# A change to a kernel

A Trainium2 kernel in raw Bass. Each change is traced through the code before it is run; then its result is given, and at the end why.

## The inputs

From the reference program:

~~~python
D_MODEL = 1024
BATCH = 1
SEQ = 256
DEPTH = 2
DEC_BATCH = 8
DEC_SEQ = 4
PAST_LEN = 2048
PAGE_SIZE = 128
D_MIX = D_MODEL
D_RET = D_MIX // 2
D_CONV = D_MIX - D_RET
N_RET_HEADS = 4
HEAD_DK = D_RET // N_RET_HEADS
HEAD_DV = D_RET // N_RET_HEADS
RET_CHUNK = 128
ROPE_BASE = 10000.0
CONV_WIDTH = 31
N_EXPERTS = 16
N_GROUPS = 4
EXPERTS_PER_GROUP = N_EXPERTS // N_GROUPS
TOP_K = 2
D_FF_EXPERT = D_MODEL
MOE_BLOCK = 128
N_MOD = 6
EPS = 1e-6
D_IN = 4 * D_RET + 2 * D_CONV
kernel_name = "hybrid_retention_conformer_grouped_moe_step"
_drawn_inputs = setup_inputs
def setup_inputs(seed: int = 0) -> dict:
    key = jax.random.key(seed)
    ks = jax.random.split(key, 24)
    L, D, E, F = DEPTH, D_MODEL, N_EXPERTS, D_FF_EXPERT
    def nrm(k, shape, s):
        return jax.random.normal(k, shape, jnp.float32) * s
    return {
        "x_prompt": nrm(ks[0], (BATCH, SEQ, D), 1.0),
        "x_sample": nrm(ks[1], (DEC_BATCH, DEC_SEQ, D), 1.0),
        "state_ret": nrm(ks[2], (L, DEC_BATCH, N_RET_HEADS, HEAD_DK, HEAD_DV), 0.5),
        "state_conv": nrm(ks[3], (L, DEC_BATCH, CONV_WIDTH - 1, D_CONV), 0.5),
        "c_prompt": nrm(ks[4], (BATCH, D), 1.0),
        "c_sample": nrm(ks[5], (DEC_BATCH, D), 1.0),
        "w_mod": nrm(ks[6], (L, D, N_MOD * D), 0.5 * D ** -0.5),
        "b_mod": nrm(ks[7], (L, N_MOD * D), 0.02),
        "g_mix_norm": 1.0 + nrm(ks[8], (L, D), 0.02),
        "w_in": nrm(ks[9], (L, D, D_IN), D ** -0.5),
        "w_conv": nrm(ks[10], (L, CONV_WIDTH, D_CONV), CONV_WIDTH ** -0.5),
        "b_conv": nrm(ks[11], (L, D_CONV), 0.02),
        "g_conv_ln": 1.0 + nrm(ks[12], (L, D_CONV), 0.02),
        "b_conv_ln": nrm(ks[13], (L, D_CONV), 0.02),
        "g_ret_gn": 1.0 + nrm(ks[14], (L, D_RET), 0.02),
        "w_out": nrm(ks[15], (L, D_MIX, D), D_MIX ** -0.5),
        "g_ffn_norm": 1.0 + nrm(ks[16], (L, D), 0.02),
        "w_router": nrm(ks[17], (D, E), D ** -0.5),
        "b_router": nrm(ks[18], (E,), 0.01),
        "w_exp_gate": nrm(ks[19], (L, E, D, F), D ** -0.5),
        "w_exp_up": nrm(ks[20], (L, E, D, F), D ** -0.5),
        "w_exp_down": nrm(ks[21], (L, E, F, D), F ** -0.5),
        "g_final": 1.0 + nrm(ks[22], (D,), 0.02),
    }
def setup_inputs(seed=0):
    import zlib
    import numpy as np
    out = dict(_drawn_inputs(seed))
    spreads = {}
    factors = {'g_conv_ln': 3.086,
     'b_conv_ln': 3.09,
     'g_ret_gn': 4.585,
     'g_final': 7.989,
     'b_router': 2.68}
    for name, (base, spread) in spreads.items():
        noise = np.random.default_rng([zlib.crc32(name.encode()), seed]).standard_normal(out[name].shape)
        drawn = base * np.exp(spread * noise) if base else spread * noise
        out[name] = __import__('jax').numpy.asarray(drawn.astype(out[name].dtype))
    for name, factor in factors.items():
        out[name] = (out[name] * factor).astype(out[name].dtype)
    return out
~~~

## The kernel

This version passes the check below. Parts that the changes do not touch are left out, as marked.

~~~python
import math
from contextlib import ExitStack
import numpy as np
import concourse.bass as bass
from concourse import mybir
L, D, SEQ, B, T_DEC = 2, 1024, 256, 8, 4
NS = B * T_DEC
T = SEQ + NS
P = 128
KC = D // P
TILES = [(0, P), (P, P), (2 * P, NS)]
H, DH = 4, 128
D_RET, D_CONV = 512, 512
CT = D_CONV // P
TAPS, HIST = 31, 30
PAST = 2048
E, GROUPS, EPG = 16, 4, 4
BLK = 64
MAXSUB = -(-T // BLK)
MAXBLK = E + (2 * T) // BLK
NC = 1 + B
NMOD = 6
EPS = 1e-6
NSLOT = 12
UK = 2
UQ = KC // UK
FRING = HIST + SEQ
SRING = HIST + T_DEC
R_GMIX, R_GFFN, R_BMOD, R_BCONV, R_GCLN, R_BCLN, R_GRET, R_GFIN, NROWS = 0, 8, 16, 64, 68, 72, 76, 80, 88
M_SH1, M_SC1, M_GT1, M_SH2, M_SC2, M_GT2 = 0, 8, 16, 24, 32, 40
NMB = NMOD * KC
LG = [math.log(1.0 - 2.0 ** (-5.0 - h)) for h in range(H)]
CDEC_P = [math.exp(P * g) for g in LG]
CDEC_S = [math.exp(T_DEC * g) for g in LG]
CONST = [("ident", 128), ("tri", 128), ("ones", 128), ("fold", 2 * NC), ("decay", 4 * 128), ("sdecay", 4 * NS),
# ... lines 36 to 41 left out
NCONST = _o
# ... lines 43 to 86 left out
class Chain:
    def __init__(self, eng, sem):
        self.eng, self.sem, self.n = eng, sem, 0
    def link(self, ins):
        ins.then_inc(self.sem, 1)
        self.n += 1
        self.eng.wait_ge(self.sem, self.n)
def hybrid_step_kernel(nc, x_prompt, x_sample, state_ret, state_conv, c_prompt, c_sample, w_mod, b_mod, g_mix_norm,
# ... lines 95 to 98 left out
    ALU, ACT, AX = mybir.AluOpType, mybir.ActivationFunctionType, mybir.AxisListType
    ctx = ExitStack()
    with ctx:
        def sb(name, shape, dt=f32):
            return ctx.enter_context(nc.sbuf_tensor(name, shape, dt))
# ... lines 104 to 111 left out
        vec = sb("vec", [P, NROWS])
        wc = sb("wc", [P, TAPS * CT])
# ... lines 114 to 117 left out
        stat = sb("stat", [P, 2, T])
# ... lines 119 to 124 left out
        ARENA = 14976
        arena = sb("arena", [P, ARENA])
        ps = ctx.enter_context(nc.psum_tensor("ps", [P, 8, 512], f32))
        def C(name):
            o, w = COFF[name]
            return cst[:, o:o + w]
# ... lines 131 to 133 left out
        def cut(phase, *dims):
            n = int(np.prod(dims))
            o = used.get(phase, 0)
            used[phase] = o + n
            assert o + n <= ARENA, (phase, o + n)
            v = arena[:, o:o + n]
            if len(dims) == 2:
                v = v.rearrange("p (a b) -> p a b", a=dims[0])
            elif len(dims) == 3:
                v = v.rearrange("p (a b c) -> p a b c", a=dims[0], b=dims[1])
            return v
# ... lines 145 to 152 left out
        fullv = full[:, 0:CT * (FRING + B * SRING)].rearrange("p (c w) -> p c w", c=CT)
        cT = cut("mix", CT, T)
# ... lines 155 to 195 left out
        HEAD_BANK, SUM_BANK, VAR_BANK, OUT_BANK = (4, 5, 2, 0), (3, 7, 4, 5), (1, 2, 0, 3), (7, 4, 5, 6)
        STATE_BANKS = ((0, 1), (2, 3))
        STATE_ORDER = (2, 3, 0, 1)
        PAIR_BANKS = ((6, 7), (0, 5), (1, 4), (0, 5))
        CHUNKS = [c for j in range(4) for c in (j, 4 + j)]
        def sem(name):
            return ctx.enter_context(nc.semaphore(name))
# ... lines 203 to 213 left out
        names = """var_ready rstd_ready vectors_ready next_sq h_ready cb_trans cb_copied pad_ready
        inproj_done z_sig a_ready proj_copied conv_ready sconv_ready a_trans atok_copied atok_stored hist_stored rot_ready
        qd_ready ln_sum ln_centered ln_sq ln_var ln_scaled ln_sig mix_conv score_done sc_ready v_trans v_copied
        k_trans kd_ready g_sig st_done s1_copied sf_ready sf_stored Sa_loaded Sb_loaded vmask_ready snew_done
        snew_ready states_stored Sa_stored o_done o_copied gn_sum gn_centered gn_sq gn_var gn_mixed outproj_done x_mid
        norm2_sq norm2_sum h2_ready h2_trans h2_copied logits_done lg_ready ex_ready m_ready pos_done route_ready
        dchain pchain sel0_ready g0_done x0_copied gt0_done sel_ready gathered xrow_copied xg_trans xg_copied
        gate_done up_done sig_done gated h_act trans_done hT_copied selw_ready selT_done selT_copied
        down_done y_copied bchain comb_done0 comb_done1 comb_done2 comb_done3 comb_used0 comb_used1 comb_used2 comb_used3
        mod2_done mod2_evac mod2_fold mod2_added last_comb x_end""".split()
        S = {n: sem(n) for n in names}
        nums = [layer_done.num] + [S[n].num for n in names]
        assert nums == list(range(nums[0], nums[0] + len(nums)))
        layer_sems = range(nums[0], nums[-1] + 1)
        V = type("Signals", (), S)
# ... lines 229 to 232 left out
        SETUP_USES = L * 3 * UQ // NSLOT
        PRE = [3 if s < UQ else 2 for s in range(NSLOT)]
        LOADS = [p + E for p in PRE]
        FREE0 = 1
        def unit_uses(s, l, k, blocks):
            return l * PRE[s] + blocks + (SETUP_USES + k + FREE0)
        @block.sync
        def _(sp):
# ... lines 241 to 243 left out
            exp_v = [w.rearrange("l e (q k p) c -> (l e) q p k c", q=UQ, p=P) for w in (w_exp_gate, w_exp_up, w_exp_down)]
            for row, n, src in ((R_GMIX, 8, g_mix_norm), (R_GFFN, 8, g_ffn_norm), (R_BMOD, NMB, b_mod), (R_BCONV, 4, b_conv),
                                (R_GCLN, 4, g_conv_ln), (R_BCLN, 4, b_conv_ln), (R_GRET, 4, g_ret_gn)):
                sp.dma_start(vrows[row:row + n, :, :], src.rearrange("l (r p) -> r l p", p=P)).then_inc(in_rows, 16)
            for l in range(L):
                sp.dma_start(vrows[R_GFIN:R_GFIN + 8, l, :], g_final.rearrange("(r p) -> r p", p=P)).then_inc(in_rows, 16)
            sp.dma_start(wcrows[0:TAPS * CT, :, :], w_conv.rearrange("l t (c p) -> (t c) l p", p=P)).then_inc(in_rows, 16)
            with sp.Fori(0, L) as l:
                for j in range(3):
# ... lines 253 to 260 left out
            with sp.Fori(0, L) as l:
                b0 = sp.snap(blk)
                for j, slab in enumerate((2, 0, 1)):
                    for q in range(UQ):
                        s = j * UQ + q
# ... lines 266 to 300 left out
        def _(pe):
            def mm(out, lhsT, rhs, start, stop):
                return nc.tensor.matmul(out, lhsT, rhs, start=start, stop=stop, skip_group_check=True)
            def tr(out, in_, n):
                return nc.tensor.transpose(out, in_, ident[0:n, 0:n])
# ... lines 306 to 313 left out
            for l in range(L):
                tr(ps[:, 0, l * P:l * P + NROWS], vrows[0:NROWS, l, :], NROWS)
                last = tr(ps[:, 1, l * P:l * P + TAPS * CT], wcrows[0:TAPS * CT, l, :], TAPS * CT)
            last.then_inc(rows_trans, 1)
            pe.wait_ge(in_x, 48)
            for k in range(KC):
# ... lines 320 to 323 left out
                last.then_inc(x_trans, 1)
            def feature_sum(bank, src, n, width=T, arrived=None):
                for k in range(n):
                    if arrived:
                        pe.wait_ge(arrived, k + 1)
                    last = mm(ps[:, bank, 0:width], ones, src[:, k, :], k == 0, k == n - 1)
                return last
            pe.wait_ge(x_copied, KC + 1)
            feature_sum(6, big, KC).then_inc(x_summed, 1)
            pe.wait_ge(cond_ready, 1)
            pe.wait_ge(rows_copied, 2)
            pe.sem_inc(fold_done, 3)
            def mod_slab(bank, j, loads):
                for q in range(UQ):
                    s = j * UQ + q
                    pe.wait_ge(loaded[s], loads(s))
                    for kk in range(UK):
                        for nh in range(2):
                            t = 32 * (kk * 2 + nh)
                            last = mm(ps[t:t + 32, bank, :], condT[:, q * UK + kk, :], ring[:, s, kk, nh * 512:nh * 512 + 512],
                                      q == 0, q == UQ - 1)
                    last.then_inc(freed[s], 1)
            def mod_folds(bank, c0, src):
                for m in range(4):
                    last = mm(ps[:, bank, c0 + m * 2 * NC:c0 + (m + 1) * 2 * NC], src[:, m * P:(m + 1) * P], C("fold"), True, True)
                return last
            with pe.Fori(0, L) as r:
                for j in range(3):
                    pe.wait_ge(mod_evac, r * 3 + j + 1)
                    mod_slab(j, j, lambda s: r * 16 + 16)
                    pe.drain().then_inc(mod_done, 1)
                    pe.wait_ge(mod_evac, r * 3 + j + 4)
                    pe.wait_ge(mod_added, r * 3 + j + 1)
                    mod_folds(3 + j, 0, modS[:, j, :]).then_inc(fold_done, 1)
            pe.wait_ge(mod_added, 3 + 3 * L)
            pe.wait_ge(x_copied, KC)
            pe.wait_ge(in_wr, 32)
            with pe.Fori(0, L) as l:
                pe.wait_ge(cb_loaded, l * 16 + 16)
                for ct in range(CT):
                    for r in range(2):
                        last = tr(ps[:, 4 + ct // 2, (ct % 2) * 240 + r * 120:(ct % 2) * 240 + r * 120 + 120],
                                  cbt[0:120, r, ct * P:(ct + 1) * P], 120)
                    last.then_inc(V.cb_trans, 1)
                pe.wait_ge(V.h_ready, 1)
                n = 0
                for j, cols in enumerate(([0, 4, 1, 5, 2, 6, 3, 7], range(8), range(8))):
                    for q in range(UQ):
                        s = j * UQ + q
                        pe.wait_ge(loaded[s], l * (16 * LOADS[s]) + 16 * (SETUP_USES + 1))
                    for m in cols:
                        if n >= 4:
                            if n - 4 >= 8:
                                pe.wait_ge(V.proj_copied, n - 4 - 8 + 1)
                            elif n % 2 == 0:
                                pe.wait_ge(V.a_ready, (n - 4) // 2 + 1)
                            else:
                                pe.wait_ge(V.z_sig, (n - 4) // 2 + 1)
                        for k in range(KC):
                            last = mm(ps[:, n % 4, 0:T], ring[:, j * UQ + k // UK, k % UK, m * P:(m + 1) * P], hT[:, k, :],
                                      k == 0, k == KC - 1)
                            if m == cols[-1] and k % UK == UK - 1 and k < KC - 1:
                                last.then_inc(freed[j * UQ + k // UK], 1)
                            if n in (8, 16) and k == 0:
                                last.then_inc(freed[j * UQ - 1], 1)
                        last.then_inc(V.inproj_done, 1)
                        n += 1
                    if j == 1:
                        pe.wait_ge(V.a_ready, 4)
                        pe.wait_ge(V.cb_copied, 4)
                        for ct in range(CT):
                            tr(ps[0:HIST, 4, ct * P:(ct + 1) * P], fullv[:, ct, FRING - HIST:FRING], P)
                        for ct in range(CT):
                            last = tr(ps[0:NS, 5, ct * P:(ct + 1) * P], rtmp[:, ct, :], P)
                        last.then_inc(V.a_trans, 1)
                for t, bank in enumerate((3, 7, 2)):
                    t0, m = TILES[t]
                    pe.wait_ge(V.proj_copied, 16)
                    for h in range(H):
                        last = tr(ps[0:m, bank, h * P:(h + 1) * P], proj[:, 8 + h, t0:t0 + m], P)
                        if t == 0 and h == 0:
                            last.then_inc(freed[3 * UQ - 1], 1)
                    last.then_inc(V.v_trans, 1)
                pe.wait_ge(V.conv_ready, 1)
                pe.wait_ge(V.sconv_ready, 1)
                feature_sum(1, cT, CT).then_inc(V.ln_sum, 1)
                pe.wait_ge(V.rot_ready, 1)
                pe.wait_ge(V.atok_copied, 2)
                for c in range(2):
                    for h in range(H):
                        last = mm(ps[:, 4 + c, h * P:(h + 1) * P], proj[:, 4 + h, c * P:(c + 1) * P], proj[:, h, c * P:(c + 1) * P],
                                  True, True)
                    last.then_inc(V.score_done, 1)
                for h in range(H):
                    last = mm(ps[0:NS, 0, h * NS:(h + 1) * NS], proj[:, 4 + h, SEQ:T], proj[:, h, SEQ:T], True, True)
                last.then_inc(V.score_done, 1)
                mod_slab(6, 0, lambda s: l * (16 * LOADS[s]) + 16 * (SETUP_USES + 2))
                pe.drain().then_inc(V.mod2_done, 1)
                pe.wait_ge(V.v_copied, 3)
                for t, bank in enumerate((2, 7, 0)):
                    if t == 2:
                        pe.wait_ge(V.sc_ready, 3)
                    t0, m = TILES[t]
                    for h in range(H):
                        last = tr(ps[0:m, bank, h * P:(h + 1) * P], proj[:, 4 + h, t0:t0 + m], P)
                    last.then_inc(V.k_trans, 1)
                for c, bank in enumerate((3, 7)):
                    pe.wait_ge(V.kd_ready, c + 1)
                    for h in range(H):
                        last = mm(ps[:, bank, h * P:(h + 1) * P], kd[:, c, h * P:(h + 1) * P], vt[:, c, h * P:(h + 1) * P], True, True)
                    last.then_inc(V.st_done, 1)
                pe.wait_ge(V.ln_sq, 1)
                feature_sum(1, lnsq, CT).then_inc(V.ln_var, 1)
                pe.wait_ge(V.mod2_evac, 1)
                mod_slab(6, 1, lambda s: l * (16 * LOADS[s]) + 16 * (SETUP_USES + 2))
                pe.drain().then_inc(V.mod2_done, 1)
                pe.wait_ge(V.kd_ready, 3)
                pe.wait_ge(V.s1_copied, 1)
                pe.wait_ge(V.qd_ready, 1)
                def head_output(h):
                    bank = HEAD_BANK[h]
                    hp = slice(h * P, (h + 1) * P)
                    mm(ps[:, bank, 0:P], vt[:, 0, hp], sc[:, 0, hp], True, False)
                    mm(ps[:, bank, P:2 * P], vt[:, 1, hp], sc[:, 1, hp], False, False)
                    mm(ps[:, bank, P:2 * P], s1[:, hp], qd[:, h, 0:P], False, False)
                    mm(ps[:, bank, SEQ:T], vt[0:NS, 2, hp], scs[0:NS, h * NS:(h + 1) * NS], False, False)
                    pe.wait_ge(V.Sa_loaded if h < 2 else V.Sb_loaded, 32)
                    for b in range(B):
                        last = mm(ps[:, bank, SEQ + b * T_DEC:SEQ + (b + 1) * T_DEC], S_h[h][:, b * P:(b + 1) * P],
                                  qd[:, h, P + b * T_DEC:P + (b + 1) * T_DEC], False, b == B - 1)
                    last.then_inc(V.o_done, 1)
                def head_states(i):
                    hp = slice(STATE_ORDER[i] * P, (STATE_ORDER[i] + 1) * P)
                    pe.wait_ge(V.vmask_ready, i + 1)
                    if i >= 2:
                        pe.wait_ge(V.snew_ready, i - 1)
                    for g in range(2):
                        last = mm(ps[:, STATE_BANKS[i % 2][g], :], kd[0:NS, 2, hp], vmasks[i % 2][0:NS, g * 512:(g + 1) * 512],
                                  True, True)
                    last.then_inc(V.snew_done, 1)
                def head_sum(h):
                    pe.wait_ge(V.o_copied, h + 1)
                    mm(ps[:, SUM_BANK[h], 0:T], ones, oS[:, h, :], True, True).then_inc(V.gn_sum, 1)
                def head_squares(h):
                    pe.wait_ge(V.gn_sq, h + 1)
                    if h == 0:
                        pe.wait_ge(V.var_ready, 2)
                    elif h < 3:
                        pe.wait_ge(V.o_copied, h + 2)
                    mm(ps[:, VAR_BANK[h], 0:T], ones, gn_sq[:, h, :], True, True).then_inc(V.gn_var, 1)
                def out_block(m, ks):
                    for k in ks:
                        last = mm(ps[:, OUT_BANK[m % 4], 0:T], ring[:, k // UK, k % UK, m * P:(m + 1) * P], hT[:, k, :],
                                  k == KC // 2, k == KC // 2 - 1)
                    return last
                CONV_K, RET_K = range(KC // 2, KC), range(0, KC // 2)
# ... lines 480 to 518 left out
                pe.wait_ge(V.x_mid, 5)
                feature_sum(7, sq2, KC, arrived=V.norm2_sq).then_inc(V.norm2_sum, 1)
                head_states(0)
                head_states(1)
# ... lines 523 to 525 left out
                pe.wait_ge(V.h2_ready, 1)
                for t, (t0, m) in enumerate(TILES):
                    for k in range(KC):
                        last = mm(ps[0:m, 4, t * E:(t + 1) * E], hT[:, k, t0:t0 + m], wr[:, k, :], k == 0, k == KC - 1)
                last.then_inc(V.logits_done, 1)
                n = 0
                pe.wait_ge(V.snew_ready, 2)
                for t, (t0, m) in enumerate(TILES):
                    for hf in range(2):
                        if n >= 4:
# ... lines 536 to 546 left out
                M = rt[:, 10, :]
                for t in range(3):
                    for u in range(t + 1):
                        mm(ps[:, 5, t * E:(t + 1) * E], C("tri") if u == t else ones, M[:, u * E:(u + 1) * E], u == 0, u == t)
                for u in range(3):
                    last = mm(ps[:, 5, 3 * E:4 * E], ones, M[:, u * E:(u + 1) * E], u == 0, u == 2)
                last.then_inc(V.pos_done, 1)
                pe.wait_ge(V.h2_copied, 6)
                def gather():
                    for t, (t0, m) in enumerate(TILES):
                        for nh in range(2):
                            last = mm(ps[nh * 64:nh * 64 + 64, 1, :], sel[0:m, t, :], h2tok[0:m, t, nh * 512:nh * 512 + 512],
                                      t == 0, t == 2)
                    return last
                def transposes(bank, src):
                    for j in range(4):
                        last = tr(ps[:, bank, j * P:(j + 1) * P], src[:, j * P:(j + 1) * P], P)
                    return last
                def chunk(src, k):
                    return src[:, (k % 4) * P + (k // 4) * BLK:(k % 4) * P + (k // 4) * BLK + BLK]
                def half_products(bank, src, s, k):
                    for nh in range(2):
                        last = mm(ps[nh * 64:nh * 64 + 64, bank, :], chunk(src, k), ring[:, s, k % UK, nh * 512:nh * 512 + 512],
                                  k == 0, k == KC - 1)
                    return last
                def combine(j):
                    for hf in range(2):
                        last = mm(ps[:, PAIR_BANKS[j][hf], 0:T], ysb[hf * 64:hf * 64 + 64, j * P:(j + 1) * P],
                                  selT[hf * 64:hf * 64 + 64, :], True, True)
                    return last
# ... lines 577 to 583 left out
                with pe.Fori(0, E) as e:
                    nsub = pe.value_load(nsubi[0:1, bass.ds(e, 1)], min_val=1, max_val=MAXSUB)
                    with pe.Fori(0, nsub):
                        pe.reg_add(nn, nn, 1)
                        def unit(s):
                            pe.wait_ge(loaded[s], l * (16 * LOADS[s]) + e * 16 + 16 * (SETUP_USES + PRE[s] + 1))
# ... lines 590 to 622 left out
                        pe.wait_ge(V.selw_ready, nn)
                        for t, (t0, m) in enumerate(TILES):
                            last = tr(ps[:, 6, t0:t0 + m], selw[0:m, t, :], m)
                        last.then_inc(V.selT_done, 1)
# ... lines 627 to 662 left out
        def _(act):
            def a(out, in_, f=ACT.Copy, **kw):
                return nc.scalar.activation(out, in_, f, **kw)
            def root(buf):
                a(buf, buf, ACT.Sqrt).then_inc(V.rstd_ready, 1)
# ... lines 668 to 691 left out
            with act.Fori(0, L) as l:
                act.wait_ge(V.pad_ready, 1)
                for ct in range(CT):
                    act.wait_ge(V.cb_trans, ct // 2 * 2 + 2)
                    a(fullv[:, ct, FRING:].rearrange("p (b w) -> p b w", b=B)[:, :, 0:HIST],
                      ps[:, 4 + ct // 2, (ct % 2) * 240:(ct % 2) * 240 + 240].rearrange("p (b w) -> p b w", b=B)) \
                        .then_inc(V.cb_copied, 1)
                act.wait_ge(V.var_ready, 1)
                root(stat[:, 1, :])
                for i in range(4):
                    act.wait_ge(V.inproj_done, 2 * i + 2)
                    if i >= 2:
                        act.wait_ge(V.a_ready, i - 1)
                    a(zsig[:, i % 2, :], ps[:, (2 * i + 1) % 4, 0:T], ACT.Sigmoid).then_inc(V.z_sig, 1)
                for n in range(16):
                    act.wait_ge(V.inproj_done, 8 + n + 1)
                    a(proj[:, n, :], ps[:, n % 4, 0:T]).then_inc(V.proj_copied, 1)
                    if n == 11:
                        act.wait_ge(V.a_trans, 1)
                        a(atok[0:HIST, 0, :], ps[0:HIST, 4, :]).then_inc(V.atok_copied, 1)
                        a(atok[0:NS, 1, :], ps[0:NS, 5, :]).then_inc(V.atok_copied, 1)
                for t, bank in enumerate((3, 7, 2)):
                    m = TILES[t][1]
                    act.wait_ge(V.v_trans, t + 1)
                    a(vt[0:m, t, :], ps[0:m, bank, :]).then_inc(V.v_copied, 1)
                act.wait_ge(V.sconv_ready, 1)
                act.wait_ge(V.mod2_done, 1)
                a(modM[:, 0, :], ps[:, 6, :]).then_inc(V.mod2_evac, 1)
                act.wait_ge(V.inproj_done, 24)
                act.wait_ge(V.ln_centered, 1)
                a(lnsq, cT, ACT.Square).then_inc(V.ln_sq, 1)
                act.wait_ge(V.proj_copied, 16)
                a(gsig, proj[:, 12:16, :], ACT.Sigmoid).then_inc(V.g_sig, 1)
                act.wait_ge(V.st_done, 1)
                act.wait_ge(V.cb_trans, CT)
                a(s1, ps[:, 3, :]).then_inc(V.s1_copied, 1)
                def copy_head(h):
                    act.wait_ge(V.o_done, h + 1)
                    a(oS[:, h, :], ps[:, HEAD_BANK[h], 0:T]).then_inc(V.o_copied, 1)
                def square_head(h):
                    act.wait_ge(V.gn_centered, h + 1)
                    a(gn_sq[:, h, :], oS[:, h, :], ACT.Square).then_inc(V.gn_sq, 1)
                def root_head(h):
                    act.wait_ge(V.var_ready, 3 + h)
                    root(gn_rstd[:, h, :])
# ... lines 737 to 740 left out
                act.wait_ge(V.var_ready, 2)
                root(stat[:, 1, :])
                copy_head(0)
                act.wait_ge(V.ln_scaled, 1)
                act.wait_ge(V.ln_var, 1)
                for ct in range(CT):
                    last = a(lnsq[:, ct, :], cT[:, ct, :], ACT.Sigmoid, scale=vec[:, R_GCLN + ct:R_GCLN + ct + 1],
                             bias=vec[:, R_BCLN + ct:R_BCLN + ct + 1])
                last.then_inc(V.ln_sig, 1)
                copy_head(1)
# ... lines 751 to 762 left out
                act.wait_ge(V.var_ready, 3 + H)
                root(stat[:, 1, :])
                act.wait_ge(V.mod2_done, 3)
                a(kd[:, 0, :], ps[:, 6, :]).then_inc(V.mod2_evac, 1)
                act.wait_ge(V.lg_ready, 1)
                a(rt[:, 1, :], rt[:, 0, :], ACT.Exp).then_inc(V.ex_ready, 1)
                n = 0
                for t, (t0, m) in enumerate(TILES):
                    for hf in range(2):
                        act.wait_ge(V.h2_trans, n + 1)
# ... lines 773 to 792 left out
                act.wait_ge(V.Sa_stored, 32)
                for i, c in enumerate(CHUNKS):
                    act.wait_ge(V.x_end, i + 1)
                    a(big[:, c, :], xT[:, c, :], ACT.Square).then_inc(V.next_sq, 1)
                act.drain().then_inc(layer_done, 1)
                act.wait_ge(layer_open, l + 1)
            act.wait_ge(fin_rs, 2)
            a(stat[:, 1, :], stat[:, 1, :], ACT.Sqrt).then_inc(fin_rs, 1)
            n = 0
            for t, (t0, m) in enumerate(TILES):
                for hf in range(2):
                    act.wait_ge(fin_tr, n + 1)
# ... lines 805 to 807 left out
        def _(dve):
            v = nc.vector
            def bc(ap2, n):
                return ap2.unsqueeze(1).to_broadcast([ap2.shape[0], n, ap2.shape[1]])
            def bl(ap2, n):
                return ap2.unsqueeze(2).to_broadcast([ap2.shape[0], ap2.shape[1], n])
# ... lines 814 to 817 left out
            v.tensor_copy(vecT[:, :, :], ps[:, 0, 0:L * P].rearrange("p (l r) -> p l r", l=L)[:, :, 0:NROWS]).then_inc(rows_copied, 1)
            v.tensor_copy(wcT[:, :, :], ps[:, 1, 0:L * P].rearrange("p (l r) -> p l r", l=L)[:, :, 0:TAPS * CT]).then_inc(rows_copied, 1)
            dve.wait_ge(rows_copied, 2)
            dve.sem_inc(mod_added, 3)
# ... lines 822 to 831 left out
            def inverse_var(ch, dst, src, n):
                ch.link(v.tensor_scalar(dst, src, 1.0 / n, EPS, ALU.mult, ALU.add))
                v.reciprocal(dst, dst).then_inc(V.var_ready, 1)
            def modulated(ch, bank, sh, sca, nth, done):
                inverse_var(ch, stat[:, 1, :], ps[:, bank, 0:T], D)
                dve.wait_ge(V.rstd_ready, nth)
                ch.link(v.tensor_tensor(hT[:, :, :], xT[:, :, :], bc(stat[:, 1, :], KC), ALU.mult))
                smp = hT[:, :, SEQ:T].rearrange("p k (b t) -> p k b t", b=B)
                ch.link(v.tensor_tensor(smp, smp, mod[:, sca:sca + KC, 1:NC].unsqueeze(3).to_broadcast([P, KC, B, T_DEC]), ALU.mult))
                v.tensor_tensor(smp, smp, mod[:, sh:sh + KC, 1:NC].unsqueeze(3).to_broadcast([P, KC, B, T_DEC]), ALU.add)
                for k in range(KC):
                    last = v.tensor_scalar(hT[:, k, 0:SEQ], hT[:, k, 0:SEQ], mod[:, sca + k, 0:1], mod[:, sh + k, 0:1],
                                           ALU.mult, ALU.add)
                last.then_inc(done, 1)
            def add_gated(ch, bank_of, gt, arrived, done):
                for m in range(KC):
                    dve.wait_ge(arrived, m + 1)
                    src = ps[:, bank_of(m), :]
                    v.tensor_tensor(rtmp[:, m, :].rearrange("p (b t) -> p b t", b=B), src[:, SEQ:T].rearrange("p (b t) -> p b t", b=B),
                                    bl(mod[:, gt + m, 1:NC], T_DEC), ALU.mult).then_inc(V.dchain, 1)
                    ch.n += 1
                    v.scalar_tensor_tensor(xT[:, m, 0:SEQ], src[:, 0:SEQ], mod[:, gt + m, 0:1], xT[:, m, 0:SEQ],
                                           ALU.mult, ALU.add)
                    dve.wait_ge(V.dchain, ch.n)
                    v.tensor_tensor(xT[:, m, SEQ:T], xT[:, m, SEQ:T], rtmp[:, m, :], ALU.add).then_inc(done, 1)
            with dve.Fori(0, L) as l:
                ch = Chain(dve, V.dchain)
                v.tensor_copy(vec[:, :], vecT[:, bass.ds(l, 1), :].rearrange("p a r -> p (a r)"))
                v.tensor_copy(wc[:, :], wcT[:, bass.ds(l, 1), :].rearrange("p a r -> p (a r)"))
                v.memset(fullv[:, :, 0:HIST], 0.0).then_inc(V.pad_ready, 1)
                ch.link(v.tensor_copy(mod[:, 0:NMB // 2, :], modT[:, bass.ds(l, 1), :, :].rearrange("p a m c -> p (a m) c")))
                def add_mod_bias(bank, c0, j):
                    o = mod[:, j * KC:(j + 1) * KC, :].rearrange("p (n m) c -> p n m c", n=2)
                    bm = vec[:, R_BMOD + j * KC:R_BMOD + (j + 1) * KC].rearrange("p (n m) -> p n m", n=2)
                    src = ps[:, bank, c0:c0 + 8 * NC].rearrange("p (m n c) -> p n m c", m=4, n=2)
                    return v.tensor_tensor(o, src, bm.unsqueeze(3).to_broadcast([P, 2, 4, NC]), ALU.add)
                def scale_to_gain(sca, gain):
                    return v.scalar_tensor_tensor(mod[:, sca:sca + KC, :], mod[:, sca:sca + KC, :], 1.0,
                                                  bl(vec[:, gain:gain + KC], NC), ALU.add, ALU.mult)
                ch.link(scale_to_gain(M_SC1, R_GMIX))
                dve.sem_inc(V.vectors_ready, 1)
                dve.wait_ge(x_summed, l + 1)
                modulated(ch, 6, M_SH1, M_SC1, 1, V.h_ready)
                for i in range(4):
                    dve.wait_ge(V.z_sig, i + 1)
                    src = ps[:, (2 * i) % 4, :]
                    dve.wait_ge(V.inproj_done, 2 * i + 1)
                    v.tensor_tensor(fullv[:, i, HIST:FRING], src[:, 0:SEQ], zsig[:, i % 2, 0:SEQ], ALU.mult)
                    v.tensor_tensor(rtmp[:, i, :], src[:, SEQ:T], zsig[:, i % 2, SEQ:T], ALU.mult)
                    v.tensor_tensor(fullv[:, i, FRING:].rearrange("p (b w) -> p b w", b=B)[:, :, HIST:],
                                    src[:, SEQ:T].rearrange("p (b t) -> p b t", b=B),
                                    zsig[:, i % 2, SEQ:T].rearrange("p (b t) -> p b t", b=B), ALU.mult).then_inc(V.a_ready, 1)
                dve.wait_ge(V.a_ready, 4)
                base = ch.n
                for tap in range(TAPS):
                    for ct in range(CT):
                        wcol = wc[:, tap * CT + ct:tap * CT + ct + 1]
                        src = fullv[:, ct, tap:tap + SEQ]
                        if tap == 0:
                            ins = v.tensor_scalar(cT[:, ct, 0:SEQ], src, wcol, vec[:, R_BCONV + ct:R_BCONV + ct + 1], ALU.mult, ALU.add)
                        else:
                            dve.wait_ge(V.dchain, ch.n - CT + 1)
                            ins = v.scalar_tensor_tensor(cT[:, ct, 0:SEQ], src, wcol, cT[:, ct, 0:SEQ], ALU.mult, ALU.add)
                        ins.then_inc(V.dchain, 1)
                        ch.n += 1
                dve.wait_ge(V.dchain, ch.n)
                dve.sem_inc(V.conv_ready, 1)
                dve.wait_ge(V.proj_copied, 8)
                for c in range(2):
                    qk = proj[:, c * H:(c + 1) * H, :]
                    v.tensor_tensor(rot[0:64, :, :], qk[64:128], bc(C("sin")[64:128], H), ALU.mult)
                    ch.link(v.tensor_tensor(rot[64:128, :, :], qk[0:64], bc(C("sin")[0:64], H), ALU.mult))
                    ch.link(v.tensor_tensor(qk, qk, bc(C("cos"), H), ALU.mult))
                    last = v.tensor_tensor(qk, qk, rot, ALU.add)
                    if c == 0:
                        ch.link(last)
                last.then_inc(V.rot_ready, 1)
                dve.wait_ge(V.rot_ready, 1)
                v.tensor_tensor(qd, proj[:, 0:4, P:T], C("qdec").rearrange("p (h t) -> p h t", h=H), ALU.mult).then_inc(V.qd_ready, 1)
                dve.wait_ge(V.ln_sum, 1)
                ch.link(v.tensor_scalar(stat[:, 0, :], ps[:, 1, 0:T], 1.0 / D_CONV, None, ALU.mult))
                v.tensor_tensor(cT, cT, bc(stat[:, 0, :], CT), ALU.subtract).then_inc(V.ln_centered, 1)
                dve.wait_ge(V.atok_stored, 16)
                dve.wait_ge(V.hist_stored, 16 * (1 + B))
                for c in range(2):
                    dve.wait_ge(V.score_done, c + 1)
                    v.tensor_tensor(sc[:, c, :], ps[:, 4 + c, :], C("decay"), ALU.mult).then_inc(V.sc_ready, 1)
                dve.wait_ge(V.score_done, 3)
                v.tensor_tensor(scs[0:NS, :], ps[0:NS, 0, 0:H * NS], C("sdecay")[0:NS], ALU.mult).then_inc(V.sc_ready, 1)
                for t, bank in enumerate((2, 7, 0)):
                    m = TILES[t][1]
                    dve.wait_ge(V.k_trans, t + 1)
                    v.tensor_tensor(kd[0:m, t, :].rearrange("p (h d) -> p h d", h=H), ps[0:m, bank, :].rearrange("p (h d) -> p h d", h=H),
                                    bl(C("kdec")[0:m, t * H:(t + 1) * H], P), ALU.mult).then_inc(V.kd_ready, 1)
                dve.wait_ge(V.g_sig, 1)
                for h in range(H):
                    last = v.scalar_tensor_tensor(proj[:, 12 + h, :], proj[:, 12 + h, :], vec[:, R_GRET + h:R_GRET + h + 1],
                                                  gsig[:, h, :], ALU.mult, ALU.mult)
                ch.link(last)
                dve.wait_ge(V.s1_copied, 1)
                dve.wait_ge(V.st_done, 2)
                for h in range(H):
                    hp = slice(h * P, (h + 1) * P)
                    last = v.scalar_tensor_tensor(sf[:, hp], s1[:, hp], CDEC_P[h], ps[:, 7, hp], ALU.mult, ALU.add)
                last.then_inc(V.sf_ready, 1)
                def center(h):
                    dve.wait_ge(V.gn_sum, h + 1)
                    v.scalar_tensor_tensor(oS[:, h, :], ps[:, SUM_BANK[h], 0:T], -1.0 / DH, oS[:, h, :],
                                           ALU.mult, ALU.add).then_inc(V.gn_centered, 1)
                def sample_state(i):
                    h = STATE_ORDER[i]
                    dve.wait_ge(V.snew_done, i + 1)
                    for g in range(2):
                        part = S_h[h][:, g * 512:(g + 1) * 512]
                        last = v.scalar_tensor_tensor(part, part, CDEC_S[h], ps[:, STATE_BANKS[i % 2][g], :], ALU.mult, ALU.add)
                    last.then_inc(V.snew_ready, 1)
                def head_var(h):
                    dve.wait_ge(V.gn_var, h + 1)
                    inverse_var(ch, gn_rstd[:, h, :], ps[:, VAR_BANK[h], 0:T], DH)
                def head_mix(h):
                    dve.wait_ge(V.rstd_ready, 3 + h)
                    ch.link(v.tensor_tensor(oS[:, h, :], oS[:, h, :], gn_rstd[:, h, :], ALU.mult))
                    v.tensor_tensor(hT[:, h, :], oS[:, h, :], proj[:, 12 + h, :], ALU.mult).then_inc(V.gn_mixed, 1)
                dve.wait_ge(V.ln_var, 1)
                inverse_var(ch, stat[:, 1, :], ps[:, 1, 0:T], D_CONV)
                dve.wait_ge(V.rstd_ready, 2)
                v.tensor_tensor(cT, cT, bc(stat[:, 1, :], CT), ALU.mult).then_inc(V.ln_scaled, 1)
                center(0)
                center(1)
                dve.wait_ge(V.ln_sig, 1)
                for ct in range(CT):
                    last = v.tensor_scalar(cT[:, ct, :], cT[:, ct, :], vec[:, R_GCLN + ct:R_GCLN + ct + 1],
                                           vec[:, R_BCLN + ct:R_BCLN + ct + 1], ALU.mult, ALU.add)
                ch.link(last)
                center(2)
                v.tensor_tensor(hT[:, 4:8, :], cT, lnsq, ALU.mult).then_inc(V.mix_conv, 1)
                center(3)
                dve.wait_ge(V.mod2_fold, 1)
# ... lines 970 to 986 left out
                def r3(n):
                    return rt[:, n, :].rearrange("p (t e) -> p t e", t=3)
                def r4(n):
                    return rt[:, n, :].rearrange("p (a e) -> p a e", e=EPG)
                def col(n, k=3):
                    return rt[:, n, 0:k]
                def over_e(ap, n=E):
                    return ap.unsqueeze(2).to_broadcast([P, ap.shape[1], n])
                def tt(o, x, y, op):
                    ch.link(v.tensor_tensor(o, x, y, op))
# ... lines 997 to 1019 left out
                def first_of(score, key, onehot, width):
                    ch.link(v.tensor_reduce(col(2), score, AX.X, ALU.max))
                    tt(onehot, score, over_e(col(2), width), ALU.is_equal)
                    tt(onehot, onehot, bc(key, 3), ALU.mult)
                    ch.link(v.tensor_reduce(col(6), onehot, AX.X, ALU.max))
                    tt(onehot, onehot, over_e(col(6), width), ALU.is_equal)
                first_of(gsc, C("gkey"), gm, GROUPS)
                gme = rt[:, 5, 0:12].unsqueeze(2).to_broadcast([P, 12, EPG])
                tt(r4(7), pv, gme, ALU.mult)
                ch.link(v.tensor_scalar(rt[:, 5, 12:24], rt[:, 5, 0:12], -1.0, None, ALU.add))
                tt(r4(7), r4(7), rt[:, 5, 12:24].unsqueeze(2).to_broadcast([P, 12, EPG]), ALU.add)
                first_of(r3(7), C("ekey"), r3(8), E)
# ... lines 1032 to 1047 left out
                ch.link(v.scalar_tensor_tensor(slot0, c0[0], 1000.0, c0[1], ALU.add, ALU.mult))
                ch.link(v.tensor_scalar(slot0, slot0, -1000.0, None, ALU.add))
                iota = C("iota")
                for t in range(3):
                    last = v.tensor_scalar(sel[:, t, :], iota[:, 0:BLK], slot0[:, t:t + 1], None, ALU.is_equal)
                last.then_inc(V.sel0_ready, 1)
                cnt, nsubs, ends, prev = rt[:, 14, 0:E], rt[:, 14, E:2 * E], rt[:, 14, 2 * E:3 * E], rt[:, 12, 0:E]
# ... lines 1055 to 1077 left out
                def take(j):
                    for c, bank in ((j, PAIR_BANKS[j][0]), (4 + j, PAIR_BANKS[j][1])):
                        v.scalar_tensor_tensor(xT[:, c, 0:SEQ], ps[:, bank, 0:SEQ], mod[:, M_GT2 + c, 0:1], xT[:, c, 0:SEQ],
                                               ALU.mult, ALU.add)
                        last = v.tensor_tensor(rtmp[:, c, :], ps[:, bank, SEQ:T], rtmp[:, c, :], ALU.add)
                    last.then_inc(comb_used[j], 1)
                nb = dve.value_load(nsubi[0:1, E:E + 1], min_val=E, max_val=MAXBLK)
                with dve.Fori(0, nb) as n:
# ... lines 1086 to 1091 left out
                    v.tensor_tensor(selw[:, :, :], selw[:, :, :], selw1[:, :, :], ALU.add).then_inc(V.selw_ready, 1)
                    v.tensor_scalar(slots[:, :, :], slots[:, :, :], -float(BLK), None, ALU.add).then_inc(V.bchain, 1)
                    dve.wait_ge(V.bchain, n * 3 + 2)
                    for t in range(3):
                        v.tensor_scalar(sel[:, t, :], iota[:, 0:BLK], slots[:, 0, t:t + 1], None, ALU.is_equal)
                    for t in range(3):
                        last = v.tensor_scalar(sel1[:, t, :], iota[:, 0:BLK], slots[:, 1, t:t + 1], None, ALU.is_equal)
                    last.then_inc(V.bchain, 1)
                    dve.wait_ge(V.bchain, n * 3 + 3)
# ... lines 1101 to 1122 left out
                for i, c in enumerate(CHUNKS):
                    dve.wait_ge(V.last_comb, i // 2 + 1)
                    src = ps[:, PAIR_BANKS[i // 2][i % 2], :]
                    v.tensor_tensor(rtmp[:, c, :].rearrange("p (b t) -> p b t", b=B), src[:, SEQ:T].rearrange("p (b t) -> p b t", b=B),
                                    bl(mod[:, M_GT2 + c, 1:NC], T_DEC), ALU.mult).then_inc(V.dchain, 1)
                    ch.n += 1
                    v.scalar_tensor_tensor(xT[:, c, 0:SEQ], src[:, 0:SEQ], mod[:, M_GT2 + c, 0:1], xT[:, c, 0:SEQ], ALU.mult, ALU.add)
                    dve.wait_ge(V.dchain, ch.n)
                    v.tensor_tensor(xT[:, c, SEQ:T], xT[:, c, SEQ:T], rtmp[:, c, :], ALU.add).then_inc(V.x_end, 1)
                dve.drain().then_inc(layer_done, 1)
                dve.wait_ge(layer_open, l + 1)
            dve.wait_ge(x_summed, L + 1)
            v.tensor_scalar(stat[:, 1, :], ps[:, 6, 0:T], 1.0 / D, EPS, ALU.mult, ALU.add).then_inc(fin_rs, 1)
            dve.wait_ge(fin_rs, 1)
            v.reciprocal(stat[:, 1, :], stat[:, 1, :]).then_inc(fin_rs, 1)
            dve.wait_ge(fin_rs, 3)
            for k in range(KC):
# ... lines 1140 to 1143 left out
        def _(pool):
# ... lines 1145 to 1150 left out
            with pool.Fori(0, L) as l:
# ... lines 1152 to 1155 left out
                def state(h):
                    return S_h[h].rearrange("p (b e) -> p b e", b=B)
                def dstate(v5, h):
                    return v5[bass.ds(l, 1), h].rearrange("a d b e -> (a d) b e")
                for h in (0, 1):
                    pool.dma_start(state(h), dstate(ret_v, h)).then_inc(V.Sa_loaded, 16)
                pool.wait_ge(V.vectors_ready, 1)
                pool.wait_ge(V.cb_copied, CT)
                pool.wait_ge(V.a_ready, CT)
                pc = Chain(pool, V.pchain)
                win = fullv[:, :, FRING:].rearrange("p c (b w) -> p c b w", b=B)
# ... lines 1167 to 1169 left out
                for rnd in range(4):
# ... lines 1171 to 1184 left out
                    if rnd in (1, 2):
                        pc.link(gp.tensor_tensor(csum, csum, slot[:, 0], ALU.add))
                gp.tensor_tensor(cT[:, :, SEQ:T], csum, slot[:, 0], ALU.add).then_inc(V.sconv_ready, 1)
                pool.wait_ge(V.atok_copied, 2)
                pool.dma_start(conv_p[bass.ds(l, 1), 0].rearrange("a t c -> (a t) c"), atok[0:HIST, 0, :]).then_inc(V.atok_stored, 16)
                for b in range(B):
                    pool.dma_start(conv_s[bass.ds(l, 1), b, HIST - T_DEC:HIST, :].rearrange("a t c -> (a t) c"),
                                   atok[b * T_DEC:(b + 1) * T_DEC, 1, :]).then_inc(V.hist_stored, 16)
                pool.wait_ge(V.a_trans, 1)
                pool.wait_ge(V.sconv_ready, 1)
                pool.wait_ge(V.conv_ready, 1)
                for h in (2, 3):
                    pool.dma_start(state(h), dstate(ret_v, h)).then_inc(V.Sb_loaded, 16)
# ... lines 1198 to 1209 left out
                for i, h in enumerate(STATE_ORDER):
                    pool.wait_ge(V.snew_ready, i + 1)
                    pool.dma_start(dstate(rets_v, h), state(h)).then_inc(V.states_stored if i < 2 else V.Sa_stored, 16)
                pool.wait_ge(V.sf_stored, 16)
                with pool.If(l < L - 1):
# ... lines 1215 to 1224 left out
_INS = ['x_prompt', 'x_sample', 'state_ret', 'state_conv', 'c_prompt', 'c_sample', 'w_mod', 'b_mod', 'g_mix_norm', 'w_in',
        'w_conv', 'b_conv', 'g_conv_ln', 'b_conv_ln', 'g_ret_gn', 'w_out', 'g_ffn_norm', 'w_router', 'b_router',
        'w_exp_gate', 'w_exp_up', 'w_exp_down', 'g_final']
_OUTS = [(1, SEQ, D), (B, T_DEC, D), (L, 1, H, DH, DH), (L, 1, HIST, D_CONV), (L, B, H, DH, DH), (L, B, HIST, D_CONV)]
def kernel(**inputs):
    import concourse.bacc as bacc
    from concourse.bass_utils import run_bass_kernel_spmd
    nc = bacc.Bacc("TRN2", target_bir_lowering=False, num_devices=1)
    arrays = {name: np.ascontiguousarray(inputs[name]) for name in _INS}
    arrays["consts"] = constants()
    args = [nc.dram_tensor(f"in_{n}", a.shape, mybir.dt.from_np(a.dtype), kind="ExternalInput").ap() for n, a in arrays.items()]
    args += [nc.dram_tensor(f"out_{i}", s, mybir.dt.float32, kind="ExternalOutput").ap() for i, s in enumerate(_OUTS)]
    hybrid_step_kernel(nc, *args)
    r = run_bass_kernel_spmd(nc, [{f"in_{n}": a for n, a in arrays.items()}], core_ids=[0])
    return tuple(r.results[0][f"out_{i}"] for i in range(len(_OUTS)))
~~~

## The check

Each version is built for the chip and then run in the instruction-level simulator with its race detector on. The run must end, and the outputs must be finite and agree with the reference within bounds. A version can fail by a data race, a semaphore race, a deadlock, NaN or inf, wrong values, a read of memory that it has not written, or a refusal by the build. The simulator fills memory that was never written with NaN and refuses most reads of bytes that still belong to an earlier tile.

## Change 1, to the kernel above

~~~diff
--- before.py
+++ after.py
@@ -388,6 +388,11 @@
                                 last.then_inc(freed[j * UQ - 1], 1)
                         last.then_inc(V.inproj_done, 1)
                         n += 1
+                        if n == 20:
+                            pe.wait_ge(V.atok_copied, 2)
+                            pe.wait_ge(V.conv_ready, 1)
+                            pe.wait_ge(V.sconv_ready, 1)
+                            feature_sum(6, cT, CT).then_inc(V.ln_sum, 1)
                     if j == 1:
                         pe.wait_ge(V.a_ready, 4)
                         pe.wait_ge(V.cb_copied, 4)
@@ -404,11 +409,7 @@
                         if t == 0 and h == 0:
                             last.then_inc(freed[3 * UQ - 1], 1)
                     last.then_inc(V.v_trans, 1)
-                pe.wait_ge(V.conv_ready, 1)
-                pe.wait_ge(V.sconv_ready, 1)
-                feature_sum(1, cT, CT).then_inc(V.ln_sum, 1)
                 pe.wait_ge(V.rot_ready, 1)
-                pe.wait_ge(V.atok_copied, 2)
                 for c in range(2):
                     for h in range(H):
                         last = mm(ps[:, 4 + c, h * P:(h + 1) * P], proj[:, 4 + h, c * P:(c + 1) * P], proj[:, h, c * P:(c + 1) * P],
@@ -872,7 +873,7 @@
                 dve.sem_inc(V.vectors_ready, 1)
                 dve.wait_ge(x_summed, l + 1)
                 modulated(ch, 6, M_SH1, M_SC1, 1, V.h_ready)
-                for i in range(4):
+                def gate_in(i):
                     dve.wait_ge(V.z_sig, i + 1)
                     src = ps[:, (2 * i) % 4, :]
                     dve.wait_ge(V.inproj_done, 2 * i + 1)
@@ -881,19 +882,34 @@
                     v.tensor_tensor(fullv[:, i, FRING:].rearrange("p (b w) -> p b w", b=B)[:, :, HIST:],
                                     src[:, SEQ:T].rearrange("p (b t) -> p b t", b=B),
                                     zsig[:, i % 2, SEQ:T].rearrange("p (b t) -> p b t", b=B), ALU.mult).then_inc(V.a_ready, 1)
-                dve.wait_ge(V.a_ready, 4)
-                base = ch.n
-                for tap in range(TAPS):
-                    for ct in range(CT):
-                        wcol = wc[:, tap * CT + ct:tap * CT + ct + 1]
-                        src = fullv[:, ct, tap:tap + SEQ]
-                        if tap == 0:
-                            ins = v.tensor_scalar(cT[:, ct, 0:SEQ], src, wcol, vec[:, R_BCONV + ct:R_BCONV + ct + 1], ALU.mult, ALU.add)
-                        else:
-                            dve.wait_ge(V.dchain, ch.n - CT + 1)
-                            ins = v.scalar_tensor_tensor(cT[:, ct, 0:SEQ], src, wcol, cT[:, ct, 0:SEQ], ALU.mult, ALU.add)
-                        ins.then_inc(V.dchain, 1)
-                        ch.n += 1
+                    dve.wait_ge(V.a_ready, i + 1)
+                tap_done = [0] * CT
+                def conv_tap(ct, tap):
+                    wcol = wc[:, tap * CT + ct:tap * CT + ct + 1]
+                    src = fullv[:, ct, tap:tap + SEQ]
+                    if tap == 0:
+                        ins = v.tensor_scalar(cT[:, ct, 0:SEQ], src, wcol, vec[:, R_BCONV + ct:R_BCONV + ct + 1], ALU.mult, ALU.add)
+                    else:
+                        dve.wait_ge(V.dchain, tap_done[ct])
+                        ins = v.scalar_tensor_tensor(cT[:, ct, 0:SEQ], src, wcol, cT[:, ct, 0:SEQ], ALU.mult, ALU.add)
+                    ins.then_inc(V.dchain, 1)
+                    ch.n += 1
+                    tap_done[ct] = ch.n
+                FIRST = (range(0, 13), range(0, 8), range(0, 8))
+                gate_in(0)
+                for tap in FIRST[0]:
+                    conv_tap(0, tap)
+                for i in (1, 2):
+                    gate_in(i)
+                    for n, tap in enumerate(FIRST[i]):
+                        conv_tap(i - 1, FIRST[i - 1][-1] + 1 + n)
+                        conv_tap(i, tap)
+                gate_in(3)
+                rest = [[(ct, tap) for tap in range(start, TAPS)] for ct, start in ((0, 21), (1, 16), (2, 8), (3, 0))]
+                for n in range(TAPS):
+                    for taps in rest:
+                        if n < len(taps):
+                            conv_tap(*taps[n])
                 dve.wait_ge(V.dchain, ch.n)
                 dve.sem_inc(V.conv_ready, 1)
                 dve.wait_ge(V.proj_copied, 8)
@@ -909,7 +925,7 @@
                 dve.wait_ge(V.rot_ready, 1)
                 v.tensor_tensor(qd, proj[:, 0:4, P:T], C("qdec").rearrange("p (h t) -> p h t", h=H), ALU.mult).then_inc(V.qd_ready, 1)
                 dve.wait_ge(V.ln_sum, 1)
-                ch.link(v.tensor_scalar(stat[:, 0, :], ps[:, 1, 0:T], 1.0 / D_CONV, None, ALU.mult))
+                ch.link(v.tensor_scalar(stat[:, 0, :], ps[:, 6, 0:T], 1.0 / D_CONV, None, ALU.mult))
                 v.tensor_tensor(cT, cT, bc(stat[:, 0, :], CT), ALU.subtract).then_inc(V.ln_centered, 1)
                 dve.wait_ge(V.atok_stored, 16)
                 dve.wait_ge(V.hist_stored, 16 * (1 + B))
~~~

### Trace

1. The hunks in order.
 - PE, in-projection: once `n == 20`, waits on atok_copied 2, conv_ready and sconv_ready are added, then `feature_sum(6, cT, CT)`, which writes bank 6 and increments ln_sum.
 - PE, after the v transposes: the conv_ready and sconv_ready waits, `feature_sum(1, ...)` and the atok_copied wait are removed; the rot_ready wait stays.
 - DVE, gating: the loop becomes `gate_in(i)`, with a wait on `a_ready, i + 1` at its end.
 - DVE, convolution: `conv_tap` with a `tap_done` list and a new tap order; it touches fullv, cT, wc, vec and dchain.
 - DVE, mean: `stat[:, 0, :]` is now read from `ps[:, 6, 0:T]` instead of bank 1.

2. Tap coverage. `FIRST` gives channel tile 0 taps 0..12. With i=1, n=0..7, tile 0 receives 13..20 and tile 1 receives 0..7. With i=2, tile 1 receives `FIRST[1][-1] + 1 + n` = 8..15 and tile 2 receives 0..7. `rest` starts at 21, 16, 8 and 0, running to 30. Each tile gets 31 taps once, in ascending order, with tap 0 first, so the bias is set before accumulation. The total is 124 increments, the same as before.

3. Does each accumulating tap wait for its own predecessor? `tap_done[ct] = ch.n` is stored after the increment, and the next tap of that tile executes `dve.wait_ge(V.dchain, tap_done[ct])`. During FIRST[0] this is a wait on the immediately preceding instruction. In the last trips, where only tile 3 remains, it is the same. All dchain increments near here come from DVE in queue order, so the count identifies the instruction. The final `dve.wait_ge(V.dchain, ch.n)` covers every tap before `sem_inc(V.conv_ready, 1)`.

4. Is fullv ready when a tap reads it? Tile i is read only after `gate_in(i)`, whose last instruction increments a_ready, and the wait for i+1 follows. The three writes of `gate_in` complete in DVE's strict FIFO, with the increment on the last. Columns 0..29 come from the memset that increments pad_ready, and many chained waits lie between. The tap reads are sound. The name `base` disappears; no printed line reads it.

5. Could the slower a_ready stall PE or ACT for ever? PE at n=4 needs a_ready 1, at n=6 a_ready 2, at n=8 a_ready 3, at n=10 a_ready 4. `gate_in(3)` needs z_sig 4 and inproj_done 7, that is, matmul groups n=0..7. Group 6 needs a_ready 2 and group 7 needs `z_sig, 2`, both obtained from earlier groups. ACT for i=3 waits on a_ready 2. DVE's interleaved taps need nothing from PE. The ordering is a chain without a loop.

6. Can PE's new wait at n=20 be met? Groups 0..19 have incremented inproj_done to 20. ACT's copy index 11 waits on `8 + 11 + 1` = 20, then on a_trans, which PE issued after j=1, and then increments atok_copied twice. conv_ready needs only step 5. sconv_ready comes from Pool, which waits on vectors_ready, cb_copied and a_ready; its rounds are partly left out, so a wait inside them cannot be judged. The printed lines show no cycle.

7. Did the removed waits protect anything that now lacks protection? The score matmuls of the `c` loop write banks 4 and 5, whose last earlier readers are the atok copies; `atok_copied, 2` was waited on earlier in the same PE queue.

8. Can the feature sum overwrite something still live in bank 6? The prior contents are the squared-x sum, read by `inverse_var(ch, stat[:, 1, :], ps[:, bank, 0:T], D)` with bank 6. That read is linked before h_ready is raised, and PE waited on h_ready before the projection. The groups n=16..23 use banks 0..3 only. The first matmul has start true and the fourth has stop true, 288 columns, within one bank. The write side into bank 6 is ordered.

9. Who writes bank 6 next, and does it wait for the DVE read? After the sum, PE issues groups 20..23, the v transposes to banks 3, 7 and 2, `pe.wait_ge(V.rot_ready, 1)`, the scores to banks 4, 5 and 0, and then `mod_slab(6, 0, ...)`. That slab writes `ps[t:t + 32, bank, :]` for t = 0, 32, 64, 96: all 128 partitions and all 512 columns of bank 6.

10. DVE's order is: rotation, `last.then_inc(V.rot_ready, 1)`, the qd multiply, `dve.wait_ge(V.ln_sum, 1)`, then the read `ps[:, 6, 0:T]` into stat. rot_ready is raised before the read, so PE's rot_ready wait does not cover it. qd_ready also precedes the read and is waited on only after both slabs.

11. Other PE waits between the sum and the slab: proj_copied 12 for n=23 and then 16 (ACT work on banks 0..3), and `loaded[s]` at `16 * (SETUP_USES + 2)` past the layer base. None is raised by DVE after the mean. The loads come from SP, whose lines there are left out; the slots' printed releases are PE's `freed` increments. Nothing printed ties a load to ln_centered. The first PE wait that implies the mean is `pe.wait_ge(V.ln_sq, 1)`: ACT's square waits on ln_centered. It stands after slab 0. `mod2_evac` concerns slab 1 and is also later.

12. In the old arrangement the mean sat in bank 1. Its next writer on PE was `feature_sum(1, lnsq, CT)`, behind ln_sq and so behind ln_centered. Bank 6 was not touched by DVE there. Moving the sum to bank 6 therefore removes the order between reader and next writer.

13. Consequence. PE's slab matmul and DVE's mean read share bank 6 and all quadrants with nothing between them. The Trainium skill's PSUM page says a TensorE write and a VectorE read on the same bank and quadrant at once raise a collision and return wrong data, and that such accesses must be semaphore-guarded by bank. Even without overlap in time, the slab could replace the sum before it is read. The new early ln_sum makes DVE's wait short but is no guard against PE.

14. Weighing. Tap order, dchain counts and the new PE waits hold up. The unordered pair, `mod_slab(6, 0, ...)` against `ps[:, 6, 0:T]`, is present in each layer on every schedule as a missing order, so the race detector should report it before any wrong value is compared. The remaining uncertainty is an unseen SP or Pool wait that could order or block it. The forecast is a data race on PSUM bank 6.

Verdict before the run: it fails with a data race (chance of passing: 5 in 100).

### Result

The version failed with a data race.

~~~text
PsumBankConflict: PSUM bank conflict (core 0): PE WRITE(ps) and the earlier DVE READ(ps) both use PSUM bank 6, partitions 0-31, and nothing orders them: the earlier instruction is DVE instruction #174 and engine PE is only synchronized with DVE instructions through #172.
Prior Instruction I-2223 : DVE TensorScalarPtr wait:S[ln_sum]>=1 out=[dt.float32@stat_set:[[576, 128], [1, 288]]] in=[dt.float32@ps_set+3072:[[4096, 128], [1, 288]], 0.001953125] op0=AluOpType.mult reverse0=False op1=AluOpType.bypass reverse1=False apply_transpose=False is_tensor_scalar_addr=False is_scalar_tensor_tensor=False is_tensor_tensor_scan=False negate_second_output=False  update:S[dchain]++1
Current Instruction I-961 :  PE Matmult wait:S[unit_loaded0]>=R[PE_tmp_958] out=[dt.float32@ps_set+3072:[[4096, 32], [1, 512]]] in=[dt.float32@ring_set:[[24576, 128], [1, 512]], dt.float32@condT_set:[[256, 128], [1, 32]]] start_tensor_calc=True stop_tensor_calc=False tile_size=(128, 32) tile_position=(0, 0) 
~~~

## Trying a fix

Step 13 found this fault: I-961 is slab 0's first matmul into bank 6, and I-2223 is DVE's mean read, instruction #174, while PE is synchronized only through #172. PE needs `ln_centered` before slab 0, which keeps the sum early and its bank.

~~~diff
--- before.py
+++ after.py
@@ -419,4 +419,5 @@
                     last = mm(ps[0:NS, 0, h * NS:(h + 1) * NS], proj[:, 4 + h, SEQ:T], proj[:, h, SEQ:T], True, True)
                 last.then_inc(V.score_done, 1)
+                pe.wait_ge(V.ln_centered, 1)
                 mod_slab(6, 0, lambda s: l * (16 * LOADS[s]) + 16 * (SETUP_USES + 2))
                 pe.drain().then_inc(V.mod2_done, 1)
~~~

DVE waits for the mean's dchain increment before the subtraction that raises `ln_centered`, so the new wait puts slab 0 after the bank 6 read. That subtraction needs only `rot_ready` and `ln_sum`, both earlier than slab 0, so no cycle forms. The signal rises once per layer and no count changes. The remaining risk is a second conflict hidden behind the first, perhaps in left-out lines; the printed users of the moved banks appear ordered. Chance of passing: 90 in 100.

The patched version passed the check.

The run confirms that the added wait closes the bank 6 pair and that the rest of change 1 passes with it; the patched version was not run on a chip. The patch cures the fault and keeps the early sum. It also keeps slab 0 from overlapping the subtraction, which the race did not require. Moving slab 0 behind `pe.wait_ge(V.sc_ready, 3)` would also order it; that was not run. "needs only `rot_ready` and `ln_sum`" leaves out the mean's `dchain`, which DVE raises itself, so it adds no cycle.

## Why change 1 failed

The skill's PSUM page supplies the rule: accesses by two engines to one bank and quadrant must be ordered by a semaphore. Before the change, bank 1's next PE writer also stood behind `sc_ready` and `kd_ready`, both raised after the mean. That page measures collisions as error 1004 with wrong data, so a run on a chip can give wrong results. How often the two overlap was not measured.

The trace in hindsight. The forecast was right. Steps 9 to 11 decided it.

Step 11 is false in "The first PE wait that implies the mean is `pe.wait_ge(V.ln_sq, 1)`". PE meets `pe.wait_ge(V.sc_ready, 3)` earlier, and DVE raises `sc_ready` after the mean. That wait still stands after slab 0, so the finding holds.

Step 12 is false in "Bank 6 was not touched by DVE there": `modulated(ch, 6, ...)` reads it on DVE, ordered by `h_ready`.

Steps 6 and 11 left Pool and SP lines open. The message settles that no unseen wait covers this pair. The patched version settles that the new waits at `n == 20` complete in the simulator. No second fault showed.

To carry over. When a result is moved to another PSUM bank, find the next writer of the new bank in its engine's queue and check that some wait before it is on a signal raised once the last read is complete. A signal that the reading engine raises before that read does not count. Any other pair of accesses by different engines to one bank and quadrant, reads included, needs an order too.
